# A change to a kernel

A Trainium2 kernel in raw Bass. Each change is traced through the code before it is run; then its result is given, and at the end why.

## The inputs

From the reference program:

~~~python
D_MODEL = 1024
BATCH = 1
SEQ = 512
DEPTH = 1
DEC_BATCH = 8
DEC_SEQ = 4
PAST_LEN = 1024
PAGE_SIZE = 128
MIX_WIDTH = D_MODEL
N_HEADS = 8
HEAD_DIM = 64
N_KV_HEADS = 4
KV_GROUP = N_HEADS // N_KV_HEADS
ATT_WIDTH = N_HEADS * HEAD_DIM
KV_WIDTH = N_KV_HEADS * HEAD_DIM
MOBA_BLOCK = 256
MOBA_TOP_K = 3
Q_BLOCK = 32
GM_WIDTH = MIX_WIDTH - ATT_WIDTH
GM_GROUPS = 8
GM_GROUP_DIM = GM_WIDTH // GM_GROUPS
GM_CHUNK = 128
IN_COLS = ATT_WIDTH + 2 * KV_WIDTH + ATT_WIDTH + 3 * GM_WIDTH
NORM_EPS = 1e-6
LN_EPS = 1e-5
kernel_name = "hymba_moba_gmlp_decoder_step"
_drawn_inputs = setup_inputs
def setup_inputs(seed: int = 0) -> dict:
    key = jax.random.key(seed)
    ks = jax.random.split(key, 14)
    n_pages = PAST_LEN // PAGE_SIZE
    n_used = DEC_BATCH * n_pages
    n_phys = n_used + max(1, n_used // 4)
    nrm = jax.random.normal
    page_table = jax.random.permutation(ks[4], n_phys)[:n_used].reshape(DEC_BATCH, n_pages).astype(jnp.int32)
    return {
        "x_prompt": nrm(ks[0], (BATCH, SEQ, D_MODEL), jnp.float32),
        "x_sample": nrm(ks[1], (DEC_BATCH, DEC_SEQ, D_MODEL), jnp.float32),
        "cache_k": nrm(ks[2], (DEPTH, n_phys, PAGE_SIZE, N_KV_HEADS, HEAD_DIM), jnp.float32),
        "cache_v": nrm(ks[3], (DEPTH, n_phys, PAGE_SIZE, N_KV_HEADS, HEAD_DIM), jnp.float32),
        "page_table": page_table,
        "g_pre": 1.0 + 0.05 * nrm(ks[5], (DEPTH, D_MODEL), jnp.float32),
        "w_in": nrm(ks[6], (DEPTH, D_MODEL, IN_COLS), jnp.float32) * D_MODEL ** -0.5,
        "g_sgu": 1.0 + 0.05 * nrm(ks[7], (DEPTH, GM_WIDTH), jnp.float32),
        "w_spatial": nrm(ks[8], (DEPTH, GM_GROUPS, GM_CHUNK, GM_CHUNK), jnp.float32) * GM_CHUNK ** -0.5,
        "b_spatial": 1.0 + 0.1 * nrm(ks[9], (DEPTH, GM_GROUPS, GM_CHUNK), jnp.float32),
        "w_out": nrm(ks[10], (DEPTH, MIX_WIDTH, D_MODEL), jnp.float32) * MIX_WIDTH ** -0.5,
        "g_post": 1.0 + 0.05 * nrm(ks[11], (DEPTH, D_MODEL), jnp.float32),
    }
def setup_inputs(seed=0):
    import zlib
    import numpy as np
    out = dict(_drawn_inputs(seed))
    spreads = {}
    factors = {}
    for name, (base, spread) in spreads.items():
        noise = np.random.default_rng([zlib.crc32(name.encode()), seed]).standard_normal(out[name].shape)
        drawn = base * np.exp(spread * noise) if base else spread * noise
        out[name] = __import__('jax').numpy.asarray(drawn.astype(out[name].dtype))
    for name, factor in factors.items():
        out[name] = (out[name] * factor).astype(out[name].dtype)
    return out
~~~

## The kernel

This version passes the check below. Parts that the changes do not touch are left out, as marked.

~~~python
from contextlib import ExitStack
import concourse.bass as bass
from concourse import mybir
fp32 = mybir.dt.float32
f32r = mybir.dt.float32r
bf16 = mybir.dt.bfloat16
i32 = mybir.dt.int32
ALU = mybir.AluOpType
ACT = mybir.ActivationFunctionType
AX = mybir.AxisListType
P = 128
D = 1024
KD = D // P
SEQ, DEC_B, DEC_T = 512, 8, 4
SMP = DEC_B * DEC_T
TOK = SEQ + SMP
HALVES = [slice(0, SEQ // 2), slice(SEQ // 2, TOK)]
WIDE = TOK - SEQ // 2
MIX_COLS = [slice(0, SEQ // 2), slice(SEQ // 2, SEQ)]
HEADS, KVH, HD = 8, 4, 64
KVW = KVH * HD
PAGE, PAGES = 128, 8
BLOCK = 256
NBLK = PAGE * PAGES // BLOCK
GRP, GCH = 8, 64
NEG = -1.0e30
RMS_EPS, LN_EPS = 1e-6, 1e-5
QSCALE = HD ** -0.5
Q_T, K_T, V_T, GA_T, U_T, VS_T, GG_T = 0, 4, 6, 8, 12, 16, 20
ORDER = ([("q", j, Q_T + j) for j in range(4)] + [("k", j, K_T + j) for j in range(2)]
# ... lines 31 to 33 left out
NT = len(ORDER)
TILE_OF = {(kind, j): n for n, (kind, j, _) in enumerate(ORDER)}
OUT_CHUNKS = [(hf, kp) for hf in range(2) for kp in range(4)]
NW = NT + len(OUT_CHUNKS)
# ... lines 38 to 76 stand in the diff
    first = 30
    for h in range(first, 2 * NT):
        u = h - first
        if h in [2 * TILE_OF["gg", gp] + 3 for gp in range(3)]:
            after(h, ("SP", (h - 3) // 2 - TILE_OF["gg", 0]))
        if u < len(UNITS):
            after(h, ("PSC", u), ("PN", u))
# ... lines 84 to 106 left out
T_OF, T_FREED_BY = {}, []
# ... lines 108 to 111 left out
    T_OF[_s] = len(T_FREED_BY)
    T_FREED_BY.extend(_by)
def freed(uses, n):
    return uses[n], sum(x == uses[n] for x in uses[:n + 1])
Z_FREED_BY = [{"q": "dve", "k": "dve", "v": "act", "vs": "act", "u": "act", "ga": "dve", "gg": "dve"}[kind]
              for kind, _, _ in ORDER for _ in range(2)]
HALF_BEFORE = {}
# ... lines 119 to 121 left out
    HALF_BEFORE[_s] = _h
# ... lines 123 to 125 left out
def lo_by(n):
    return "pool" if n < 2 or 13 <= n <= NT else "dve"
# ... lines 128 to 131 left out
def w_load_count(n):
    return sum(16 if 2 * m < NT else 32 for m in range(n // 2 % 2, n // 2 + 1, 2) if m)
def position(kind):
# ... lines 135 to 144 stand in the diff
          b_spatial, w_out, g_post, y_prompt, y_sample, k_prompt, v_prompt, k_sample, v_sample,
          sgu_sample):
    n_phys = cache_k.shape[1]
# ... lines 148 to 155 left out
    with ExitStack() as ctx:
        def sem(name):
            return ctx.enter_context(nc.semaphore(name))
# ... lines 159 to 163 left out
        def place(name, shape, dt, at):
            return nc.alloc_sbuf_tensor_at(name, shape, dt, offset=at)
        R_H = region(2 * KD * TOK * 4)
        act_hi = place("act_hi", [P, KD, TOK], f32r, R_H)
        act_lo = place("act_lo", [P, KD, TOK], f32r, R_H + KD * TOK * 4)
# ... lines 169 to 179 stand in the diff
        w_hi = place("w_hi", [P, 2, D], f32r, R_W + 16384)
        w_lo = place("w_lo", [P, 2, D], f32r, R_W + 24576)
        R_Q = region(32768)
        x_sb = place("x_sb", [P, TT, D], fp32, R_Q)
        xn = place("xn", [P, 3, D], fp32, R_Q + 20480)
        q_st = place("q_st", [P, HEADS, SEQ], f32r, R_Q)
        k_hi = place("k_hi", [P, KVH, SEQ], f32r, R_Q + 16384)
        k_lo = place("k_lo", [P, KVH, SEQ], f32r, R_Q + 24576)
# ... lines 188 to 190 left out
        R_V = region(4096 + 8192 + 10240)
# ... lines 192 to 196 left out
        v_st = place("v_st", [P, 4, KVH, 2 * HD], f32r, R_V + 4096)
        vn = place("vn", [P, TT, 512], fp32, R_V + 12288)
        VW = KVW + 2
        R_P = 24576 + 4 * 4 * VW * 4
        R_D = region(R_P + 4096 + 4096)
        k_ring = place("k_ring", [P, 2, 4, KVW], fp32, R_D)
        x_sq = place("x_sq", [P, D], fp32, R_D + 8192)
# ... lines 204 to 212 stand in the diff
        probs = place("probs", [P, 2, 2, SEQ], fp32, R_D)
        pT_hi = place("pT_hi", [P, 2, 4, 2, P], f32r, R_D + 8192)
        pT_lo = place("pT_lo", [P, 2, 4, 2, P], f32r, R_D + 16384)
        y_sb = place("y_sb", [P, TT, D], fp32, R_D)
# ... lines 217 to 223 stand in the diff
            for d in shape[1:]:
                size *= d
            return place(name, shape, dt, region(-(-size * (2 if dt == bf16 else 4) // 32) * 32))
        ident = small("ident", [P, P])
# ... lines 228 to 235 left out
        R_O = region(2048)
        o_tmp = place("o_tmp", [HD, 2, 256], fp32, R_O)
# ... lines 238 to 251 left out
        q_s = small("q_s", [P, 4, SMP])
        att_s = q_s
        kv_s = small("kv_s", [SMP, 514])
        R_OD = region(1024)
        od = place("od", [P, KVW], fp32, R_OD)
        k_own = place("k_own", [SMP, 8, SMP], fp32, R_OD)
# ... lines 258 to 270 left out
        x_ss, x_sd, x_rs = stat[:, 0:5], stat[:, 5:10], stat[:, 10:15]
# ... lines 272 to 278 left out
        def psum(name, cols):
            return ctx.enter_context(nc.psum_tensor(name, [P, cols], fp32))
        Z = [psum("Z0", 512), psum("Z1", 512)]
# ... lines 282 to 288 stand in the diff
        x_in = [sem(f"x_in{t}") for t in range(TT)]
        xr_in = [sem(f"xr_in{t}") for t in range(TT)]
        gpre_in, wsp_in, b_in, gsgu_in, pages_in, gpost_in = (
            sem(n) for n in ("gpre_in", "wsp_in", "b_in", "gsgu_in", "pages_in", "gpost_in"))
        w_in_s = [sem("w_in0"), sem("w_in1")]
# ... lines 294 to 304 stand in the diff
        ug_done = sem("ug_done")
        x_std = sem("x_std")
        xn_done = sem("xn_done")
        xt_full = sem("xt_full")
        x_hi = sem("x_hi")
        x_split = sem("x_split")
# ... lines 311 to 313 left out
        z_free = {"act": sem("z_free_act"), "dve": sem("z_free_dve")}
        z_hi = sem("z_hi")
        t_full = sem("t_full")
# ... lines 317 to 323 stand in the diff
        dsc, down, own_taken = sem("dsc"), sem("down"), sem("own_taken")
        d_bias = sem("d_bias")
        d_exp = sem("d_exp")
        dpv = sem("dpv")
        od_done = sem("od_done")
# ... lines 329 to 335 left out
        o_hi = sem("o_hi")
        att_done = sem("att_done")
# ... lines 338 to 351 left out
            return k_ring[:, m % 2, :, :] if m % 4 < 2 else k_ring2[:, m % 2, :, :]
        def bank_free(eng, n):
# ... lines 354 to 363 stand in the diff
            return zga[:, k, cs] if k < KVH else zgg[:, k - KVH, cs]
        def mix_ready(eng, k, half):
            eng.wait_ge(z_full, 2 * NT - 1 + half)
            if k < KVH:
                eng.wait_ge(att_done, 4 * k + 2 + 2 * half)
# ... lines 369 to 391 left out
            return (w_hi if hi else w_lo)[:, n % 2, :]
        block = ctx.enter_context(nc.Block())
# ... lines 394 to 400 stand in the diff
                    for n in (2 * m - 4, 2 * m - 3):
                        sp.wait_ge(w_split[lo_by(n)], lo_count(n))
                    if 2 * (m - 2) >= NT:
                        sp.wait_ge(ys, m - 1 - NT // 2)
                if 2 * m < NT:
                    col = ORDER[2 * m][2] * P
                    dst, src = w_raw[:, m % 2, :].rearrange("p (k c) -> p k c", k=KD), w_in_v[:, :, col:col + 2 * P]
# ... lines 408 to 446 left out
            queue = []
            for m in range(2, NW // 2):
                queue.append((2 * (2 * m - 4) + 0.1 if 2 * m < NT + 6 else 2 * NT + 1, load_w, m))
            for m in range(4, 16):
# ... lines 451 to 457 stand in the diff
            queue.sort(key=lambda q: q[0])
            rest_at = HALF_BEFORE["PSC", 15] + 0.7
# ... lines 460 to 478 left out
        def _(pool):
            count = [0]
            def link(ins):
                count[0] += 1
                ins.then_inc(pool_step, 1)
                pool.wait_ge(pool_step, count[0])
# ... lines 485 to 491 left out
            pool.wait_ge(pool_step, 6)
            def select(t, pattern, op, fill, base, mult):
# ... lines 494 to 499 stand in the diff
            for c in range(KVH):
                for r in range(2):
                    m = own_mask[32 * c:32 * c + 32, r, :].rearrange("p (b t) -> p b t", t=DEC_T)
# ... lines 503 to 507 left out
            select(bd_mask[:, :, :], [[-4, DEC_B], [0, DEC_T]], ALU.is_ge, 0.0, 0, 1)
            select(bd_mask[:, :, :], [[4, DEC_B], [0, DEC_T]], ALU.is_ge, 0.0, 3, -1)
            for n in range(1, 4):
# ... lines 511 to 519 stand in the diff
                    .then_inc(w_split["pool"], 1)
            split_lo(0)
            split_lo(1)
            pool.wait_ge(xn_done, 2 * TT)
            nc.gpsimd.memset(v_ring[:, :, :, KVW:VW], 1.0).then_inc(ones_made, 1)
            pool.dma_start(wsp[:, :, :], w_spatial[0].rearrange("g t s -> t g s")).then_inc(wsp_in, 16)
            pool.wait_ge(wsp_in, 16)
            nc.gpsimd.affine_select(out=wsp[:, :, :], in_=wsp[:, :, :], pattern=[[0, GRP], [-1, P]],
                                    compare_op=ALU.is_ge, fill=0.0, base=0, channel_multiplier=1)\
# ... lines 529 to 549 stand in the diff
                    src = kvn[:, tt % 2, :] if tt < 4 else kv_s[:, :]
                    pool.wait_ge(t_free["act"], freed(T_FREED_BY, T_OF[s])[1])
                    landed = stored_kv[tt % 2] if tt < 4 else stored_kvs
                    pool.dma_start(kv_rows(k_prompt, k_sample, tt), src[:, 0:KVW]).then_inc(landed, 16)
                    pool.dma_start(kv_rows(v_prompt, v_sample, tt), src[:, KVW:2 * KVW]).then_inc(landed, 16)
# ... lines 555 to 564 left out
                elif kind == "LNM":
                    tt = s[1]
                    R = ROWS[tt]
# ... lines 568 to 581 left out
        def _(act):
            chain = [0]
            def link(ins):
                chain[0] += 1
                ins.then_inc(act_chain, 1)
                act.wait_ge(act_chain, chain[0])
# ... lines 588 to 594 left out
            def x_stats(tt):
                R = ROWS[tt]
# ... lines 597 to 604 left out
            for s in SCHEDULE:
                kind = s[0]
                if kind == "XT":
                    tt = s[1]
                    R = ROWS[tt]
# ... lines 610 to 623 left out
                elif kind == "Z":
                    n, half = s[1], s[2]
                    h = 2 * n + half
                    what, j, _ = ORDER[n]
                    if half == 0 and n >= 1:
                        split_hi(n + 1)
                    cols = HALVES[half]
# ... lines 631 to 645 stand in the diff
                        if n == TILE_OF["vs", 0] and half == 0:
                            act.wait_ge(t_full, T_OF["WT",] + 2)
# ... lines 648 to 654 stand in the diff
                        if g >= 2:
                            act.wait_ge(z_free["dve"], freed(Z_FREED_BY, GATE_HALVES[g - 2])[1])
                        nc.scalar.activation(th[:, g % 2, 0:wide], bank[:, 0:wide], ACT.Tanh, scale=0.5).then_inc(z_hi, 1)
# ... lines 658 to 661 left out
                elif kind == "KVN":
                    n, tt = T_OF[s], s[1]
                    R = ROWS[tt]
# ... lines 665 to 668 left out
                    if tt < 4:
                        act.wait_ge(t_free["act"], freed(T_FREED_BY, n)[1])
                        nc.scalar.activation(v_st[:, tt, :, 0:HD], kvn[:, tt % 2, KVW:].rearrange("p (h d) -> p h d", h=KVH), ACT.Copy)\
                            .then_inc(vst_hi, 1)
# ... lines 673 to 681 stand in the diff
                        cs = slice(n * P, (n + 1) * P)
                        nc.scalar.activation(pd[:, cs], S[:, cs], ACT.Exp, bias=bbias[:, n // 2, n % 2:n % 2 + 1])
# ... lines 684 to 690 left out
                elif kind == "VSN":
                    tt = s[1]
                    R = ROWS[tt]
# ... lines 694 to 728 left out
                elif kind == "ATT":
                    u = s[1]
# ... lines 731 to 737 stand in the diff
                    nc.scalar.activation(act_hi[:, k, MIX_COLS[half]], mixed(k, MIX_COLS[half]), ACT.Copy).then_inc(mix_hi, 1)
                elif kind == "YF":
# ... lines 740 to 745 left out
                elif kind in ("Y", "YS", "YH", "Y2"):
                    for c in OUT_SPLITS.get(s, []):
                        split_hi(NT + c)
                    def squares(hf, tt):
# ... lines 750 to 756 left out
                        R = ROWS[tt]
# ... lines 758 to 763 left out
                    elif kind == "Y2":
                        tt = s[1]
                        R = ROWS[tt]
# ... lines 767 to 771 left out
        def _(dve):
            chain = [0]
            def link(ins):
                chain[0] += 1
                ins.then_inc(dve_chain, 1)
                dve.wait_ge(dve_chain, chain[0])
# ... lines 778 to 781 left out
            def x_norm(tt):
                R = ROWS[tt]
                dve.wait_ge(x_std, tt + 1)
                link(nc.vector.reciprocal(x_rs[0:R, tt:tt + 1], x_sd[0:R, tt:tt + 1]))
                if tt >= 3:
# ... lines 787 to 793 stand in the diff
                if kind == "XT":
# ... lines 795 to 801 stand in the diff
                        dve.wait_ge(x_hi, 2 * tt + 2 if tt == 4 else 2 * tt + kk + 1)
                        nc.vector.tensor_tensor(act_lo[:, 4 * kk:4 * kk + 4, tokens(tt)],
                                                X_BANK[tt][kk][:, 0:4 * R].rearrange("p (k t) -> p k t", k=4),
                                                act_hi[:, 4 * kk:4 * kk + 4, tokens(tt)].bitcast(fp32), ALU.subtract)\
                            .then_inc(x_split, 1)
# ... lines 807 to 812 left out
                elif kind == "ZE":
                    n, half = s[1], s[2]
                    h = 2 * n + half
                    what, j, _ = ORDER[n]
                    cols = HALVES[half]
                    wide = cols.stop - cols.start
                    bank, half0 = Z[h % 2], SEQ // 2
# ... lines 820 to 840 stand in the diff
                        dst = zga if what == "ga" else zgg
                        dve.wait_ge(z_hi, 12 + g + 1)
                        if g == 0:
                            dve.wait_ge(t_full, T_OF["VSN", 4] + 1)
# ... lines 845 to 864 left out
                elif kind == "KVN":
                    tt = s[1]
                    if tt < 4:
                        dve.wait_ge(vst_hi, tt + 1)
                        nc.vector.tensor_tensor(v_st[:, tt, :, HD:], kvn[:, tt % 2, KVW:].rearrange("p (h d) -> p h d", h=KVH),
                                                v_st[:, tt, :, 0:HD].bitcast(fp32), ALU.subtract).then_inc(vst_done, 1)
                elif kind == "KTR":
                    m = s[1]
                    dve.wait_ge(k_in[m % 4], 64 * (m // 4 + 1))
                    if m >= 4:
# ... lines 875 to 889 stand in the diff
                    link(nc.vector.tensor_reduce(omax, own_s[:, :, :], AX.X, ALU.max))
                elif kind == "DSM":
                    r = s[1]
                    dve.wait_ge(dsc, 4 * r + 4)
# ... lines 894 to 953 left out
                elif kind == "VSN":
                    tt, n = s[1], T_OF[s]
                    R = ROWS[tt]
# ... lines 957 to 969 left out
                elif kind == "LNM":
                    tt = s[1]
                    R = ROWS[tt]
# ... lines 973 to 983 left out
                elif kind == "PN":
                    u = s[1]
                    keys = P * (UNITS[u][1] + 1)
                    for g in range(2):
                        dve.wait_ge(p_exp, 2 * u + g + 1)
                        link(nc.vector.reciprocal(rsum[:, u % 2, g:g + 1], psums[:, u % 2, g:g + 1]))
                        part = probs[:, u % 2, g, 0:keys]
                        nc.vector.tensor_scalar(part, part, rsum[:, u % 2, g:g + 1], 0.5, ALU.mult, ALU.mult).then_inc(p_norm, 1)
                elif kind == "PTR":
                    u, n = s[1], T_OF[s]
                    blocks = UNITS[u][1] + 1
                    for g in range(2):
                        dve.wait_ge(pT_hi_done, 2 * u + g + 1)
                        nc.vector.tensor_tensor(pT_lo[:, u % 2, 0:blocks, g, :],
                                                T[(n + g) % 2][:, 0:blocks * P].rearrange("p (j q) -> p j q", q=P),
                                                pT_hi[:, u % 2, 0:blocks, g, :].bitcast(fp32), ALU.subtract)\
                            .then_inc(t_free["dve"], 1)
                elif kind == "ATT":
                    u = s[1]
# ... lines 1003 to 1013 stand in the diff
                    dve.wait_ge(b_in, 32)
                    if gp:
                        dve.wait_ge(sp_done, gp)
                    nc.vector.tensor_tensor(sp_sum[:, :].rearrange("p (c t) -> p c t", t=P), T[n % 2][:, :].rearrange("p (c t) -> p c t", t=P),
                                                 b_bc[:, gp, :].unsqueeze(1).broadcast_to([P, 4, P]), ALU.add).then_inc(t_free["dve"], 1)
# ... lines 1019 to 1021 left out
                elif kind == "SPS":
# ... lines 1023 to 1025 left out
                    src = T[n % 2][:, 0:4 * SMP].rearrange("p (g b t) -> p g b t", g=4, t=DEC_T)
# ... lines 1027 to 1049 left out
                elif kind in ("Y", "YS", "YH", "Y2"):
                    for c in OUT_SPLITS.get(s, []):
                        split_lo(NT + c)
                    def scaled(hf, tt, n):
                        R = ROWS[tt]
# ... lines 1055 to 1066 left out
                    elif kind == "Y2":
                        tt = s[1]
                        n = TT + Y_ORDER.index(tt)
                        R = ROWS[tt]
# ... lines 1071 to 1074 left out
                        for hf in range(2):
                            cs = slice(hf * 512, (hf + 1) * 512)
                            dve.wait_ge(y_out, n + 1 if hf else tt + 1)
                            nc.vector.scalar_tensor_tensor(y_sb[0:R, tt, cs], y_sb[0:R, tt, cs], y_rs[0:R, tt:tt + 1],
                                                           x_res[0:R, tt, cs], ALU.mult, ALU.add).then_inc(y_done, 1)
        @block.tensor
        def _(pe):
            mm = nc.tensor.matmul
# ... lines 1083 to 1090 stand in the diff
                    pe.wait_ge(xn_done, 2 * tt + kk + 1)
                    for k in range(4):
                        last = nc.tensor.transpose(X_BANK[tt][kk][:, k * R:(k + 1) * R],
                                                   xn[0:R, tt % 3, (4 * kk + k) * P:(4 * kk + k + 1) * P], ident[0:R, 0:R])
                    last.then_inc(xt_full, 1)
            def project(hf, tt, kp, first, end):
                R = ROWS[tt]
                for e in range(2):
# ... lines 1099 to 1102 left out
                    last = mm(Y[hf][tt][0:R, :], act_hi[:, k, tokens(tt)], wl, start=False, stop=(end and e == 1))
                return last
            for s in SCHEDULE:
# ... lines 1106 to 1140 left out
                elif kind == "KVN":
# ... lines 1142 to 1146 left out
                    for j in range(4):
                        last = turn(n, j * P, kv32[:, j, tokens(tt)], P, ROWS[tt])
                    last.then_inc(t_full, 1)
                elif kind == "DSC":
# ... lines 1151 to 1169 stand in the diff
                                last = mm(O[0][32 * c:32 * c + 32, r * SMP:(r + 1) * SMP], q_own[:, r, c, e, :, :].rearrange("p b q -> p (b q)"), k_own[:, 2 * c + e, :],
                                          start=(e == 0), stop=(e == 1))
                    last.then_inc(down, 1)
                elif kind == "DPT":
                    r = s[1]
                    pe.wait_ge(d_exp, r + 1)
                    for e in range(2):
                        bank_free(pe, n + e)
                        for j in range(4):
                            last = turn(n + e, j * P, pd[:, (4 * e + j) * P:(4 * e + j + 1) * P], P, P)
# ... lines 1180 to 1203 left out
                elif kind == "DOT":
# ... lines 1205 to 1207 left out
                    for c in range(2):
                        last = turn(n, c * P, od[:, c * P:(c + 1) * P], P, P)
                    last.then_inc(t_full, 1)
                elif kind == "VSN":
# ... lines 1212 to 1215 left out
                    for j in range(4):
                        last = turn(n, j * P, zvs[:, j, tokens(tt)], P, ROWS[tt])
                    last.then_inc(t_full, 1)
                elif kind == "PSC":
# ... lines 1220 to 1227 stand in the diff
                    for g in range(2):
                        if u:
                            pe.wait_ge(p_exp, 2 * u - 1 + g)
# ... lines 1231 to 1235 left out
                elif kind == "PTR":
                    u = s[1]
                    for g in range(2):
                        pe.wait_ge(p_norm, 2 * u + g + 1)
                        bank_free(pe, n + g)
                        for j in range(UNITS[u][1] + 1):
                            last = turn(n + g, j * P, probs[:, u % 2, g, j * P:(j + 1) * P], P, P)
                        last.then_inc(t_full, 1)
                elif kind == "PPV":
                    u = s[1]
                    kvh, i = UNITS[u]
                    by, count = freed(T_FREED_BY, T_OF["PTR", u] + 1)
                    pe.wait_ge(t_free[by], count)
# ... lines 1249 to 1261 stand in the diff
                    gp = s[1]
                    bank_free(pe, n)
                    pe.wait_ge(vn_done, TT)
                    for c in range(4):
                        for e in range(2):
                            g = 2 * gp + e
                            last = mm(T[n % 2][e * HD:(e + 1) * HD, c * P:(c + 1) * P], vn[:, c, g * GCH:(g + 1) * GCH], wspT[:, g, :], start=True, stop=True)
# ... lines 1269 to 1322 left out
def kernel(**inputs):
# ... lines 1324 to 1328 left out
    for name in _INS:
        a = np.ascontiguousarray(inputs[name])
        arrays[f"in_{name}"] = a
        args.append(nc.dram_tensor(f"in_{name}", a.shape, mybir.dt.from_np(a.dtype), kind="ExternalInput").ap())
# ... lines 1333 to 1337 left out
~~~

## The check

Each version is built for the chip and then run in the instruction-level simulator with its race detector on. The run must end, and the outputs must be finite and agree with the reference within bounds. A version can fail by a data race, a semaphore race, a deadlock, NaN or inf, wrong values, a read of memory that it has not written, or a refusal by the build. The simulator fills memory that was never written with NaN and refuses most reads of bytes that still belong to an earlier tile.

## Change 1, to the kernel above

~~~diff
--- before.py
+++ after.py
@@ -38,39 +38,41 @@
 TT = 5
 ROWS = [P] * 4 + [SMP]
 Y_ORDER = [4, 0, 1, 2, 3]
+WARM = 2
 UNITS = [(kvh, i) for kvh in range(KVH) for i in range(4)]
 def schedule():
     s = [("XT", tt) for tt in range(TT)] + [("Z", 0, 0), ("ZE", 0, 0), ("Z", 0, 1), ("ZE", 0, 1)]
     side = {}
     def after(n, *steps):
         side.setdefault(n, []).extend(steps)
-    for m, h in enumerate((2, 4, 5, 7, 9, 10, 11, 13, 14, 16, 17, 18, 21, 22, 23, 25)):
+    for m, h in enumerate((3, 4, 5, 6, 9, 10, 11, 12, 15, 16, 17, 18, 21, 22, 23, 24)):
         after(h, ("KTR", m))
     after(5, ("WT",))
     after(6, ("WB",))
-    for u, h in enumerate((9, 9, 11, 14, 20, 20, 23, 26)):
-        after(h, ("DSC", u))
+    after(8, ("DSC", 0), ("DSC", 1))
+    after(12, ("KOW",))
+    after(13, ("DSC", 2), ("DSC", 3), ("DOWN",))
+    after(14, ("OWN",), ("DSM", 0))
+    after(16, ("DEX", 0))
     after(16, ("KVN", 4), ("KVN", 0))
     for n in range(3):
         after(17 + n, ("KVN", 1 + n))
-    after(17, ("DOWN",))
-    after(18, ("DSM", 0))
-    after(19, ("DEX", 0))
-    after(20, ("DPT", 0))
-    for pg in range(8):
-        after(21 + pg * 7 // 8, ("DPV", 0, pg))
-    after(26, ("DSM", 1))
-    after(27, ("DEX", 1))
-    after(28, ("DOD", 0))
-    after(29, ("DOT", 0))
+    after(18, ("DPT", 0))
+    after(20, ("DSC", 4), ("DSC", 5), ("DPV", 0, 0), ("DPV", 0, 1))
+    after(22, ("DPV", 0, 2), ("DPV", 0, 3))
+    after(24, ("DPV", 0, 4), ("DPV", 0, 5))
+    for n, h in enumerate((24, 25, 27, 28, 29)):
+        after(h, ("VSN", n))
+    after(25, ("DSC", 6), ("DSC", 7), ("DPV", 0, 6), ("DPV", 0, 7))
+    after(26, ("DSM", 1), ("DOD", 0))
+    after(27, ("DOT", 0))
+    after(28, ("DEX", 1))
     after(29, ("DPT", 1))
-    for n in range(TT):
-        after(24 + n, ("VSN", n))
-    after(29, ("LN",))
+    after(30, ("LN",))
     for n, tt in enumerate((4, 0, 1, 2, 3)):
         after(31 + 2 * n, ("LNM", tt))
     for pg in range(8):
-        after(30 + pg, ("DPV", 1, pg))
+        after(31 + pg // 2 * 2, ("DPV", 1, pg))
     after(38, ("DOD", 1))
     after(39, ("DOT", 1))
     after(42, ("AS",))
@@ -135,10 +137,6 @@
     return {s: n for n, s in enumerate(s for s in SCHEDULE if s[0] == kind)}
 MIX_N = position("MIX")
 LNM_N = position("LNM")
-def o_bank(u):
-    return u % 2 if HALF_BEFORE["PPV", u] > HALF_BEFORE["DOD", 1] + 1 else 0
-def o_bank_before(u):
-    return [v for v in range(u) if o_bank(v) == o_bank(u)][-1:]
 def tokens(tt):
     return slice(tt * P, tt * P + ROWS[tt])
 def build(nc, x_prompt, x_sample, cache_k, cache_v, page_table, g_pre, w_in, g_sgu, w_spatial,
@@ -169,11 +167,13 @@
         ZB = 4 * TOK * 4
         R_Z = region(3 * ZB)
         zu = place("zu", [P, 4, TOK], fp32, R_Z)
-        qbd = [place("qbd0", [P, 4, KVH, 2, 32], fp32, R_Z), place("qbd1", [P, 4, KVH, 2, 32], fp32, R_Z + ZB // 2)]
+        qbd = place("qbd", [P, 2, 4, KVH, 2, 32], fp32, R_Z)
         zvs = place("zvs", [P, 4, TOK], fp32, R_Z + ZB)
         zga = place("zga", [P, 4, TOK], fp32, R_Z + ZB)
         kv32 = place("kv32", [P, 4, TOK], fp32, R_Z + 2 * ZB)
         zgg = place("zgg", [P, 4, TOK], fp32, R_Z + 2 * ZB)
+        g_row = place("g_row", [1, D], fp32, R_Z + ZB)
+        ones_row = place("ones_row", [1, P], fp32, R_Z + ZB + 4096)
         wsp = place("wsp", [P, GRP, P], fp32, R_Z + ZB)
         R_W = region(16384 + 16384)
         w_raw = place("w_raw", [P, 2, 2 * D], fp32, R_W)
@@ -204,9 +204,6 @@
         k_ring2 = place("k_ring2", [P, 2, 4, KVW], fp32, R_V + 12288)
         kT = place("kT", [P, 2, 2, 4, 8, 32], fp32, R_D + 8192)
         v_ring = place("v_ring", [P, 4, 4, VW], fp32, R_D + 24576)
-        qk_hi = place("qk_hi", [P, 2, SEQ], f32r, R_D + R_P)
-        qk_lo = place("qk_lo", [P, 2, SEQ], f32r, R_D + R_P + 4096)
-        g_pre_bc = place("g_pre_bc", [P, D], fp32, R_D + 24576)
         pd = place("pd", [P, PAGE * PAGES], fp32, R_D + R_P)
         pdT = place("pdT", [P, 4, 8, 32], fp32, R_D + R_P + 4096)
         q_own = place("q_own", [32, 2, KVH, 2, 4, 8], fp32, R_D + R_P)
@@ -217,7 +214,6 @@
         g_post_bc = place("g_post_bc", [P, D], fp32, R_D + 24576)
         b_bc = place("b_bc", [P, 4, P], fp32, R_D + 28672)
         th = place("th", [P, 2, WIDE], fp32, R_D + R_P)
-        att = place("att", [P, 2, P], fp32, R_D + R_P + 2304)
         sp_sum = place("sp_sum", [P, 512], fp32, R_D + R_P + 4096)
         def small(name, shape, dt=fp32):
             size = 1
@@ -282,7 +278,9 @@
         T = [psum("T0", 512), psum("T1", 512)]
         S = psum("S", 1024)
         O = [psum("O0", 512), psum("O1", 512)]
-        X_BANK = [[S[:, 0:512], S[:, 512:1024]], [O[0][:, :], O[1][:, :]], [T[0][:, :], T[1][:, :]],
+        def o_at(u, rows, cols):
+            return O[0][rows, 256 * (u % 2) + cols.start:256 * (u % 2) + cols.stop]
+        X_BANK = [[S[:, 0:512], S[:, 512:1024]], [O[0][:, :], O[1][:, :]], [O[0][:, :], O[1][:, :]],
                   [S[:, 0:512], S[:, 512:1024]], [Z[1][:, 0:256], Z[1][:, 256:512]]]
         Y = [[Z[0][:, :], S[:, 0:512], S[:, 512:1024], Z[1][:, :], O[0][:, :]],
              [T[1][:, :], O[1][:, :], Z[0][:, :], S[:, 0:512], T[0][:, :]]]
@@ -294,11 +292,11 @@
         w_first = [sem("w_first0"), sem("w_first1")]
         k_in = [sem(f"k_in{n}") for n in range(4)]
         v_in = [sem(f"v_in{n}") for n in range(4)]
-        staged = [sem(f"staged{n}") for n in range(6)]
         stored_kv = [sem("stored_kv0"), sem("stored_kv1")]
         stored_kvs = sem("stored_kvs")
         stored, stored_sgu = sem("stored"), sem("stored_sgu")
         consts_made = sem("consts_made")
+        g_full = sem("g_full")
         pool_step = sem("pool_step")
         wsp_masked = sem("wsp_masked")
         vn_done = sem("vn_done")
@@ -317,7 +315,7 @@
         t_free = {"act": sem("t_free_act"), "dve": sem("t_free_dve")}
         vst_hi, vst_done = sem("vst_hi"), sem("vst_done")
         rep_done = sem("rep_done")
-        qbd_done = sem("qbd_done")
+        qbd_done, qbd_act = sem("qbd_done"), sem("qbd_act")
         kt_done = sem("kt_done")
         ones_made = sem("ones_made")
         k_own_done = sem("k_own_done")
@@ -354,10 +352,16 @@
             if n >= 2:
                 by, count = freed(T_FREED_BY, n - 2)
                 eng.wait_ge(t_free[by], count)
+            else:
+                eng.wait_ge(xn_done, 2 * TT)
         def z_bank_free(eng, h):
             if h >= 2:
                 by, count = freed(Z_FREED_BY, h - 2)
                 eng.wait_ge(z_free[by], count)
+        def qbd_block(x, g, e):
+            frm = g * HD + e * 32
+            to = qbd[32 * x:32 * x + 32, :, :, :, e, 8 * x:8 * x + 8].rearrange("p r b k (t g) -> p k (r b) t g", g=2)[:, :, :, :, g]
+            return to, q_s[frm:frm + 32, :, :].rearrange("p k (b t) -> p k b t", t=DEC_T)
         def y_src(hf, tt):
             return Y[hf][tt] if tt < 4 else y_sum[:, hf, :]
         def mixed(k, cs):
@@ -394,7 +398,7 @@
         @block.sync
         def _(sp):
             sp.dma_start(x_sb[:, 0, :], x_src[0]).then_inc(x_in[0], 16)
-            sp.dma_start(g_pre_bc[:, :], g_pre[0:1, :].broadcast_to([P, D])).then_inc(gpre_in, 16)
+            sp.dma_start(g_row[:, :], g_pre[0:1, :]).then_inc(gpre_in, 16)
             sp.dma_start(x_sb[:, 1, :], x_src[1]).then_inc(x_in[1], 16)
             def load_w(m):
                 if m >= 2:
@@ -451,7 +455,7 @@
                 queue.append((HALF_BEFORE["KTR", m - 4] + 0.5, load_k, m))
             for m in range(16):
                 if m < 4:
-                    queue.append((14.8 + m, load_v, m))
+                    queue.append((16.8 + m, load_v, m))
                 else:
                     step = ("DPV", (m - 4) // 8, (m - 4) % 8)
                     queue.append((HALF_BEFORE[step] + 0.6, load_v, m))
@@ -494,6 +498,7 @@
                 link(nc.gpsimd.affine_select(out=t, in_=t, pattern=pattern, compare_op=op, fill=fill,
                                              base=base, channel_multiplier=mult))
             select(ident[:, :], [[-1, P]], ALU.not_equal, 1.0, 0, 1)
+            nc.gpsimd.memset(ones_row[:, :], 1.0)
             nc.gpsimd.memset(rank4[:, 0:1], 1.0).then_inc(consts_made, 1)
             select(ident_h[:, :], [[-1, P]], ALU.not_equal, 1.0, 0, 1)
             select(causal[:, :], [[-1, P]], ALU.is_ge, NEG, 0, 1)
@@ -511,9 +516,7 @@
                 nc.gpsimd.memset(rank4[:, n:n + 1], float(n + 1))
             nc.gpsimd.memset(st[:, :], 0.0)
             nc.gpsimd.memset(kv_s[:, 512:514], 1.0)
-            for r in range(2):
-                ins = nc.gpsimd.memset(qbd[r][:, :, :, :, :], 0.0)
-            ins.then_inc(consts_made, 1)
+            nc.gpsimd.memset(qbd[:, :, :, :, :, :].rearrange("p r b k e c -> p (r b k e c)"), 0.0).then_inc(consts_made, 1)
             def split_lo(n):
                 pool.wait_ge(w_hi_done, split_count(n))
                 nc.gpsimd.tensor_tensor(w_split_tile(False, n), w_tile(n), w_split_tile(True, n).bitcast(fp32), ALU.subtract)\
@@ -529,21 +532,7 @@
                 .then_inc(wsp_masked, 1)
             for s in SCHEDULE:
                 kind = s[0]
-                if kind == "ZE" and ORDER[s[1]][0] in ("q", "k") and s[2] == 1:
-                    n = s[1]
-                    what, j, _ = ORDER[n]
-                    pool.wait_ge(z_free["dve"], freed(Z_FREED_BY, 2 * n + 1)[1])
-                    for e in range(2):
-                        rows, of = slice(e * HD, (e + 1) * HD), slice(0, HD)
-                        lo_rows = slice(HD, P)
-                        if what == "q":
-                            pool.dma_start(q_st[of, 2 * j + e, :], qk_hi[rows, n % 2, :]).then_inc(staged[n], 16)
-                            pool.dma_start(q_st[lo_rows, 2 * j + e, :], qk_lo[rows, n % 2, :]).then_inc(staged[n], 16)
-                        else:
-                            for half in (of, lo_rows):
-                                pool.dma_start(k_hi[half, 2 * j + e, :], qk_hi[rows, n % 2, :]).then_inc(staged[n], 16)
-                                pool.dma_start(k_lo[half, 2 * j + e, :], qk_lo[rows, n % 2, :]).then_inc(staged[n], 16)
-                elif kind == "Z" and s[2] == 0 and s[1] >= 1 and lo_by(s[1] + 1) == "pool":
+                if kind == "Z" and s[2] == 0 and s[1] >= 1 and lo_by(s[1] + 1) == "pool":
                     split_lo(s[1] + 1)
                 elif kind == "KVN":
                     tt = s[1]
@@ -631,15 +620,27 @@
                     wide = cols.stop - cols.start
                     bank, half0 = Z[h % 2], SEQ // 2
                     act.wait_ge(z_full, h + 1)
-                    if what in ("q", "k"):
-                        if n >= 2:
-                            act.wait_ge(staged[n - 2], 64 if n - 2 < 4 else 128)
-                        if what == "k":
-                            link(nc.scalar.activation(kv32[:, j, cols], bank[:, 0:wide], ACT.Copy))
-                        elif half == 1:
+                    if what == "q":
+                        if half == 1:
                             link(nc.scalar.activation(q_s[:, j, :], bank[:, half0:wide], ACT.Copy, scale=QSCALE))
-                        nc.scalar.activation(qk_hi[:, n % 2, half * half0:(half + 1) * half0], bank[:, 0:half0], ACT.Copy,
-                                             scale=QSCALE if what == "q" else 1.0).then_inc(z_hi, 1)
+                        for e in range(2):
+                            ins = nc.scalar.activation(q_st[0:HD, 2 * j + e, half * half0:(half + 1) * half0],
+                                                       bank[e * HD:(e + 1) * HD, 0:half0], ACT.Copy, scale=QSCALE)
+                        ins.then_inc(z_hi, 1)
+                        if (n, half) == (3, 1):
+                            act.wait_ge(consts_made, 2)
+                            for x in (2, 3):
+                                for g in range(2):
+                                    for e in range(2):
+                                        ins = nc.scalar.activation(*qbd_block(x, g, e), ACT.Copy)
+                            ins.then_inc(qbd_act, 1)
+                    elif what == "k":
+                        link(nc.scalar.activation(kv32[:, j, cols], bank[:, 0:wide], ACT.Copy))
+                        for e in range(2):
+                            for to in range(2):
+                                ins = nc.scalar.activation(k_hi[to * HD:(to + 1) * HD, 2 * j + e, half * half0:(half + 1) * half0],
+                                                           bank[e * HD:(e + 1) * HD, 0:half0], ACT.Copy)
+                        ins.then_inc(z_hi, 1)
                     elif what == "v":
                         nc.scalar.activation(kv32[:, 2 + j, cols], bank[:, 0:wide], ACT.Copy).then_inc(z_free["act"], 1)
                     elif what == "vs":
@@ -648,7 +649,7 @@
                         nc.scalar.activation(zvs[:, j, cols], bank[:, 0:wide], ACT.Gelu_apprx_tanh).then_inc(z_free["act"], 1)
                     elif what == "u":
                         if half == 0:
-                            act.wait_ge(dsc, 4 if j < 2 else 8)
+                            act.wait_ge(dsc, 8 if j else 4)
                         nc.scalar.activation(zu[:, j, cols], bank[:, 0:wide], ACT.Gelu_apprx_tanh).then_inc(z_free["act"], 1)
                     else:
                         g = GATE_HALVES.index(h)
@@ -673,9 +674,6 @@
                 elif kind == "DEX":
                     r = s[1]
                     act.wait_ge(d_bias, r + 1)
-                    if r == 0:
-                        act.wait_ge(staged[4], 128)
-                        act.wait_ge(staged[5], 128)
                     if r:
                         act.wait_ge(t_full, T_OF["DPT", r - 1] + 3)
                     for n in range(8):
@@ -731,7 +729,7 @@
                     act.wait_ge(ppv, u + 1)
                     if u >= 2:
                         act.wait_ge(att_done, u - 1)
-                    nc.scalar.activation(o_tmp[:, u % 2, :], O[o_bank(u)][HD:P, 0:256], ACT.Copy).then_inc(o_hi, 1)
+                    nc.scalar.activation(o_tmp[:, u % 2, :], o_at(u, slice(HD, P), slice(0, 256)), ACT.Copy).then_inc(o_hi, 1)
                 elif kind == "MIX":
                     k, half = s[1], s[2]
                     mix_ready(act, k, half)
@@ -787,7 +785,7 @@
                     dve.wait_ge(xt_full, 2 * tt - 4)
                 for kk in range(2):
                     cs = slice(kk * 512, (kk + 1) * 512)
-                    nc.vector.scalar_tensor_tensor(xn[0:R, tt % 3, cs], x_sb[0:R, tt, cs], x_rs[0:R, tt:tt + 1], g_pre_bc[0:R, cs],
+                    nc.vector.scalar_tensor_tensor(xn[0:R, tt % 3, cs], x_sb[0:R, tt, cs], x_rs[0:R, tt:tt + 1], T[kk][0:R, :],
                                                    ALU.mult, ALU.mult).then_inc(xn_done, 1)
             for s in SCHEDULE:
                 kind = s[0]
@@ -795,7 +793,7 @@
                     tt = s[1]
                     R = ROWS[tt]
                     if tt == 0:
-                        dve.wait_ge(gpre_in, 16)
+                        dve.wait_ge(g_full, 2)
                         x_norm(0)
                         x_norm(1)
                     for kk in range(2):
@@ -820,21 +818,21 @@
                     if what in ("q", "k"):
                         cs = slice(half * half0, (half + 1) * half0)
                         dve.wait_ge(z_hi, h + 1)
-                        ins = nc.vector.scalar_tensor_tensor(qk_lo[:, n % 2, cs], bank[:, 0:half0], QSCALE if what == "q" else 1.0,
-                                                             qk_hi[:, n % 2, cs].bitcast(fp32), ALU.mult, ALU.subtract)
+                        for e in range(2):
+                            src = bank[e * HD:(e + 1) * HD, 0:half0]
+                            if what == "q":
+                                ins = nc.vector.scalar_tensor_tensor(q_st[HD:P, 2 * j + e, cs], src, QSCALE,
+                                                                     q_st[0:HD, 2 * j + e, cs].bitcast(fp32), ALU.mult, ALU.subtract)
+                                continue
+                            for to in (slice(0, HD), slice(HD, P)):
+                                ins = nc.vector.tensor_tensor(k_lo[to, 2 * j + e, cs], src, k_hi[to, 2 * j + e, cs].bitcast(fp32), ALU.subtract)
                         ins.then_inc(z_free["dve"], 1)
-                        if n in (3, 4) and half == 1:
-                            if n == 3:
-                                dve.wait_ge(consts_made, 2)
-                            for r in range(2):
-                                for x in (0, 1) if n == 3 else (2, 3):
-                                    rows = slice(32 * x, 32 * x + 32)
-                                    for g in range(2):
-                                        for e in range(2):
-                                            frm = g * HD + e * 32
-                                            to = qbd[r][rows, :, :, e, 8 * x:8 * x + 8].rearrange("p b k (t g) -> p k b t g", g=2)[:, :, :, :, g]
-                                            src = q_s[frm:frm + 32, :, 16 * r:16 * r + 16].rearrange("p k (b t) -> p k b t", t=DEC_T)
-                                            ins = nc.vector.tensor_copy(to, src)
+                        if (n, half) == (3, 1):
+                            dve.wait_ge(consts_made, 2)
+                            for x in (0, 1):
+                                for g in range(2):
+                                    for e in range(2):
+                                        ins = nc.vector.tensor_copy(*qbd_block(x, g, e))
                             ins.then_inc(qbd_done, 1)
                     elif what in ("ga", "gg"):
                         g = GATE_HALVES.index(h)
@@ -875,15 +873,16 @@
                         dve.wait_ge(dsc, m // 2 - 1)
                     nc.vector.transpose(kT[:, m // 2 % 2, m % 2, :, :, :].rearrange("p q a j -> p (q a j)"),
                                         k_slot(m).rearrange("p q c -> p (q c)")).then_inc(kt_done, 1)
-                elif kind == "DOWN":
-                    dve.wait_ge(t_free["act"], freed(T_FREED_BY, T_OF["KVN", 4])[1])
-                    nc.vector.transpose(k_own[:, :, :].rearrange("p a t -> p (a t)"), kv_s[:, 0:KVW]).then_inc(k_own_done, 1)
-                    dve.wait_ge(qbd_done, 2)
-                    for n in range(6):
-                        dve.wait_ge(staged[n], 64 if n < 4 else 128)
+                elif kind == "KOW":
+                    dve.wait_ge(z_hi, 12)
+                    for b in range(4):
+                        nc.vector.tensor_copy(k_own[:, :, :].rearrange("p (j b) t -> p b j t", b=4)[:, b, :, :],
+                                              kv32[32 * b:32 * b + 32, 0:2, SEQ:TOK]).then_inc(k_own_done, 1)
+                    dve.wait_ge(qbd_done, 1)
                     for r in range(2):
                         nc.vector.tensor_copy(q_own[:, r, :, :, :, :].rearrange("p c e b q -> p (c e) b q"),
-                                              qbd[r][0:32, :, :, :, 0:8].rearrange("p b c e q -> p (c e) b q")).then_inc(k_own_done, 1)
+                                              qbd[0:32, r, :, :, :, 0:8].rearrange("p b c e q -> p (c e) b q")).then_inc(k_own_done, 1)
+                elif kind == "OWN":
                     dve.wait_ge(down, 1)
                     nc.vector.tensor_tensor(own_s[:, :, :], O[0][:, 0:2 * SMP].rearrange("p (r x) -> p r x", r=2), own_mask[:, :, :], ALU.add).then_inc(own_taken, 1)
                     dve.wait_ge(own_taken, 1)
@@ -1003,11 +1002,11 @@
                     kvh, i = UNITS[u]
                     dve.wait_ge(o_hi, u + 1)
                     for g in range(2):
-                        link(nc.vector.tensor_tensor(att[g * HD:(g + 1) * HD, u % 2, :], O[o_bank(u)][0:HD, g * P:(g + 1) * P],
+                        link(nc.vector.tensor_tensor(o_at(u, slice(g * HD, (g + 1) * HD), slice(0, P)), o_at(u, slice(0, HD), slice(g * P, (g + 1) * P)),
                                                      o_tmp[:, u % 2, g * P:(g + 1) * P], ALU.add))
                     dve.wait_ge(z_free["dve"], freed(Z_FREED_BY, 2 * TILE_OF["ga", kvh] + i // 2)[1])
                     part = zga[:, kvh, i * P:(i + 1) * P]
-                    nc.vector.tensor_tensor(part, part, att[:, u % 2, :], ALU.mult).then_inc(att_done, 1)
+                    nc.vector.tensor_tensor(part, part, o_at(u, slice(0, P), slice(0, P)), ALU.mult).then_inc(att_done, 1)
                 elif kind == "SP":
                     gp, n = s[1], T_OF[s]
                     dve.wait_ge(t_full, n + 1)
@@ -1083,8 +1082,15 @@
             def turn(n, col, in_, rows, out_rows):
                 return nc.tensor.transpose(T[n % 2][0:out_rows, col:col + rows], in_, ident[0:rows, 0:rows])
             pe.wait_ge(consts_made, 1)
+            for _ in range(WARM):
+                mm(Z[0][:, 0:P], ident[:, :], ident[:, :], start=True, stop=True)
+            pe.wait_ge(gpre_in, 16)
+            for kk in range(2):
+                mm(T[kk][:, :], ones_row[:, :], g_row[:, 512 * kk:512 * kk + 512], start=True, stop=True).then_inc(g_full, 1)
             def turn_x(tt):
                 R = ROWS[tt]
+                if tt == 2:
+                    pe.wait_ge(x_split, 4)
                 if tt == 3:
                     pe.wait_ge(x_split, 2)
                 for kk in range(2):
@@ -1151,19 +1157,19 @@
                     u = s[1]
                     r, b = u // 4, u % 4
                     if u == 0:
-                        pe.wait_ge(qbd_done, 2)
+                        pe.wait_ge(qbd_done, 1)
+                        pe.wait_ge(qbd_act, 1)
                     pe.wait_ge(kt_done, 2 * u + 2)
                     if r:
                         pe.wait_ge(d_exp, r)
                     for e in range(2):
                         for c in range(KVH):
-                            last = mm(S[32 * c:32 * c + 32, b * 256:(b + 1) * 256], qbd[r][:, b, c, e, :],
+                            last = mm(S[32 * c:32 * c + 32, b * 256:(b + 1) * 256], qbd[:, r, b, c, e, :],
                                       kT[:, u % 2, :, :, 2 * c + e, :].rearrange("p h q j -> p (h q) j"),
                                       start=(e == 0), stop=(e == 1))
                     last.then_inc(dsc, 1)
                 elif kind == "DOWN":
-                    pe.wait_ge(qbd_done, 2)
-                    pe.wait_ge(k_own_done, 3)
+                    pe.wait_ge(k_own_done, 6)
                     for r in range(2):
                         for e in range(2):
                             for c in range(KVH):
@@ -1220,8 +1226,7 @@
                     u = s[1]
                     kvh, i = UNITS[u]
                     if i == 0:
-                        pe.wait_ge(staged[kvh], 64)
-                        pe.wait_ge(staged[4 + kvh // 2], 128)
+                        pe.wait_ge(z_free["dve"], 12)
                     if u == 0:
                         pe.wait_ge(d_exp, 2)
                     keys = max(2 * P, P * (i + 1))
@@ -1249,13 +1254,11 @@
                     if u == 0:
                         pe.wait_ge(vst_done, 4)
                         pe.wait_ge(own_taken, 1)
-                    for v in o_bank_before(u):
-                        pe.wait_ge(att_done, v + 1)
-                    if o_bank(u) and not o_bank_before(u):
-                        pe.wait_ge(od_done, 2)
+                    if u >= 2:
+                        pe.wait_ge(att_done, u - 1)
                     for j in range(i + 1):
                         for e, part in enumerate((pT_hi, pT_lo)):
-                            last = mm(O[o_bank(u)][:, 0:256], v_st[:, j, kvh, :], part[:, u % 2, j, :, :].rearrange("p g q -> p (g q)"),
+                            last = mm(o_at(u, slice(0, P), slice(0, 256)), v_st[:, j, kvh, :], part[:, u % 2, j, :, :].rearrange("p g q -> p (g q)"),
                                       start=(j == 0 and e == 0), stop=(j == i and e == 1))
                     last.then_inc(ppv, 1)
                 elif kind == "SP":
~~~

### Trace

1. Hunks in order.
- Schedule: KTR, DSC, DOWN, DSM, DEX, DPT, DPV, DOD, DOT, VSN and LN move; KOW and OWN are new; `WARM = 2`. `o_bank` and `o_bank_before` go.
- Buffers: `qbd` becomes one tensor at R_Z; `g_row` and `ones_row` go at R_Z+ZB; `qk_hi`, `qk_lo`, `g_pre_bc` and `att` go.
- PSUM: `o_at` gives two halves of O[0]; `X_BANK[2]` moves from T to O.
- Semaphores: `staged` goes; `g_full` and `qbd_act` come. `bank_free` gains an `xn_done` wait for n<2.
- SP loads one row of g_pre, and first V loads move to 16.8. Pool sets `ones_row` and one `qbd`, and loses the staging DMAs.
- ACT and DVE write `q_st`, `k_hi`, `k_lo` directly and share the `qbd` copies. The u wait is `8 if j else 4`.
- KOW fills `k_own` from `kv32`. ATT works in place. PE warms up, broadcasts g, and changes its `turn_x`, DSC, DOWN, PSC and PPV waits.

2. g broadcast. Pool sets `ones_row`, then `rank4` increments `consts_made`. A later memset's completion on every core follows that core's earlier share, and each core owns its partitions. PE waits `gpre_in` 16, writes T[0] and T[1] and raises `g_full` to 2; DVE waits 2. In `x_norm` the operands are `x_sb` (SBUF), T[kk] (PSUM) and a pointer scalar: one PSUM tensor input, legal. `g_row` takes 4096 bytes and `ones_row` 512, inside ZB = 8704. The wsp load overlays `g_row`, after `pool.wait_ge(xn_done, 2 * TT)`, which follows both broadcasts.

3. Is T overwritten while g is read? Real T users with n<2 wait `xn_done` 10 in `bank_free`. XT no longer uses T: tile 2 takes O[0], O[1]. `pe.wait_ge(x_split, 4)` covers tiles 0 and 1, and tile 1 was the previous user. DVE can reach 4 from tile 1's own transposes, so no cycle forms. Warm matmuls write Z[0] before Z(0,0), on the same PE queue.

4. `q_st` aliases `x_sb`. First trip: ACT writes it after `z_full` 1. PE passed XT 4 first, with `pe.wait_ge(xn_done, 2 * tt + kk + 1)` = 10, so DVE has finished with `x_sb`. `k_hi` and `k_lo` reach into `xn`, whose transposes precede the first `z_full` increment on PE. ACT's own reads of `x_sb` for its statistics lie earlier on its FIFO, each followed by `link`'s wait.

5. Count `z_hi`: one per q/k half, h=0..11, total 12. Gates still wait `12 + g + 1`. DVE waits h+1, then reads a bank ACT has left, and increments `z_free["dve"]` once. Twelve such halves make PSC's wait of 12 exact. For q, DVE writes rows 64..127 from the bank and rows 0..63 of `q_st`; for k, both row halves. Each has just one SBUF input, so the different-quadrant hazard does not arise.

6. `qbd` is 2·4·4·2·32·4 = 8192 bytes, below 8704. `qbd_block` merges (r b): r stride 1024, b stride 256, so 8 steps of 256 are exact. DVE writes x=0,1 and ACT x=2,3, each after `consts_made` 2. q_s is complete by `z_hi` 8 and through `link` on ACT. DSC 0 waits both semaphores.

7. Does zu overwrite live `qbd`? zu row 0 is bytes 0..2175, inside r=0: wait 4. Row 1 ends at 4351, past 4096, hence wait 8. Could KOW's read of `qbd` be later than dsc 4? KTR 7 precedes KOW, so dsc alone does not order it. DEX 0, at half 16 on ACT, waits `d_bias`, which follows OWN's dependence on DOWN, and DOWN waits `k_own_done` 6. That closes it if u comes after half 16; ORDER's lines are left out, but VSN at 24 and the passing u waits fit u starting near 24.

8. KOW. `k_own[p, 4j+b, t]` gets channel 128j+32b+p, the same as the transpose of chunk a=4j+b. Four increments plus two for `q_own` give 6, as DOWN waits. `kv32` is written through `link` before `z_hi` 12. `q_own` lies under pd; DEX 0 comes after DOWN through OWN.

9. Deadlock hunt. KTR 4 (half 9) needs dsc 1, from half 8. KTR 6 (11) needs 2. KTR 8 (15) needs 3, from 13. KTR 12 (21) needs 5, from 20. KTR 14 (23) needs 6. DSC 7 (25) needs `kt_done` 16, from 24. DSM 1 (26) needs dsc 8; DEX 1 is 28, DPT 1 is 29, PSC 0 is 30 with `d_exp` 2. DPV(0,4) at 24 follows a reload queued at about 20.6. No cycle appears.

10. ATT and PPV. PPV(u) writes O[0] half u%2 and waits `att_done` u-1, so unit u-2 is finished. Bytes are disjoint from unit u-1. Could PE write while ACT or DVE reads unit u-1 in the same bank? The Trainium skill's PSUM page makes that a collision by bank × quadrant. The old bank-0 path waited `att_done` u. What remains is the `t_free` wait on PTR(u): if ATT(u-1) stands before PTR(u) on DVE, its FIFO orders them. The lines that place PTR, PPV and ATT are left out, so this neither closes nor becomes certain.

11. Within ATT: g=0 is in place over columns 0..127, rows 0..63. g=1 reads columns 128..255, rows 0..63, and writes rows 64..127. ACT already copied those rows, as `o_hi` shows. Each instruction has one PSUM input. The final multiply follows `link`. `start=True` clears bank bits, but the earlier group is complete on PE, so its data stands. O[1] stays with the decode accumulation, which explains the dropped `od_done` wait.

12. Weighing. Counts, aliases and operands agree. The riskiest access is PPV(u) beside ATT(u-1) in O[0]; only the PTR(u) `t_free` wait, through DVE order, could close it at bank level. No printed line proves a conflict. The forecast leans to a pass, with a bank race as the main alternative.

Verdict before the run: it passes the check (chance of passing: 60 in 100).

### Result

The version failed with a data race.

~~~text
PsumBankConflict: PSUM bank conflict (core 0): PE WRITE(O0) and the earlier DVE READ(O0) both use PSUM bank 6, partitions 0-31, and nothing orders them: the earlier instruction is DVE instruction #215 and engine PE is only synchronized with DVE instructions through #211.
Prior Instruction I-3349 : DVE TensorTensor wait:S[z_free_dve]>=13 out=[dt.float32@zga_54_set:[[2176, 128], [1, 128]]] in=[dt.float32@zga_54_set:[[2176, 128], [1, 128]], dt.float32@O0_set:[[512, 128], [1, 128]]] op=AluOpType.mult  update:S[att_done]++1
Current Instruction I-5129 :  PE Matmult wait:S[t_free_dve]>=13 out=[dt.float32@O0_set+256:[[512, 128], [1, 256]]] in=[dt.float32r@pT_hi_87_set+1024:[[2048, 128], [1, 256]], dt.float32r@v_st_76_set:[[2048, 128], [1, 128]]] start_tensor_calc=True stop_tensor_calc=False tile_size=(128, 128) tile_position=(0, 0) 
~~~

## Trying a fix

Step 10 named this fault. I-5129 is PPV 1 writing O0 from column 256; I-3349 is ATT 0's closing multiply, DVE #215. The `t_free_dve` wait of 13 covers DVE only through #211. PPV u must wait for `att_done` u, since both halves share one bank.

~~~diff
--- before.py
+++ after.py
@@ -1255,6 +1255,6 @@
                         pe.wait_ge(vst_done, 4)
                         pe.wait_ge(own_taken, 1)
-                    if u >= 2:
-                        pe.wait_ge(att_done, u - 1)
+                    if u:
+                        pe.wait_ge(att_done, u)
                     for j in range(i + 1):
                         for e, part in enumerate((pT_hi, pT_lo)):
~~~

After `att_done` u, every ACT and DVE access by ATT(u-1) to O[0] is over, and ACT's next read waits for `ppv`. The removed `o_bank` code used the same wait while consecutive units shared bank 0, so a deadlock there is unlikely. Later units now wait one unit sooner, and their left-out placement is a risk. The last unit also moves from O[1] to O[0], so a left-out wait before the output matmuls could expose another bank conflict. Chance of passing: 82 in 100.

The patched version failed with a data race.

~~~text
PsumBankConflict: PSUM bank conflict (core 0): PE WRITE(O0) and the earlier DVE WRITE(O0) both use PSUM bank 6, partitions 0-31, and nothing orders them: the earlier instruction is DVE instruction #402 and engine PE is only synchronized with DVE instructions through #399. Two engines may not access one 2048-byte PSUM bank within the same 32-partition quadrant at the same time, reads included and whether or not their bytes overlap (here partitions 0-63 on DVE and 0-31 on PE): the bank is one single-ported RAM per partition and the hardware does not arbitrate. On trn2 the NEFF runs to completion and NRT reports TRAINIUM_NC_ERROR_TYPE_PSUM_COLLISION (NRT_EXEC_COMPLETED_WITH_ERR, code 1004), a colliding read can return corrupted data and a colliding Activation or DVE write is mostly dropped; measured for every pairing of a PE write, an Activation read or write and a DVE read or write in one block, clean across quadrants and across banks. Order the two with a semaphore wait, or put them on different banks. (neuron-cc's scheduler fences such pairs, in a pass concourse does not run; Tile se
~~~

### A second try, on top of the first

The run shows the first fault is gone; another that it hid now shows. DVE #402 writes O0 on partitions 0-63, the shape of an ATT sum for g=0. The PE write covers partitions 0-31. The message is cut before its instruction lines, so this is likely `Y[0][4]`, the 32-row sample tile, which is `O[0]`. Before the change, the last unit, 15, used O[1] and only unit 14 had to leave O[0]. `o_at` now puts unit 15 in O[0], so #402 is likely its sum, past the #399 that PE knows. A repair must give this early tile a finished bank. O[1] ends with DOD 1, whose `od` PE transposes in DOT. `Y[1][1]` used O[1] after unit 15 in the passing kernel, so its order already fits O[0]. Swapping the two banks adds no wait.

~~~diff
--- before.py
+++ after.py
@@ -283,6 +283,6 @@
         X_BANK = [[S[:, 0:512], S[:, 512:1024]], [O[0][:, :], O[1][:, :]], [O[0][:, :], O[1][:, :]],
                   [S[:, 0:512], S[:, 512:1024]], [Z[1][:, 0:256], Z[1][:, 256:512]]]
-        Y = [[Z[0][:, :], S[:, 0:512], S[:, 512:1024], Z[1][:, :], O[0][:, :]],
-             [T[1][:, :], O[1][:, :], Z[0][:, :], S[:, 0:512], T[0][:, :]]]
+        Y = [[Z[0][:, :], S[:, 0:512], S[:, 512:1024], Z[1][:, :], O[1][:, :]],
+             [T[1][:, :], O[0][:, :], Z[0][:, :], S[:, 0:512], T[0][:, :]]]
         x_in = [sem(f"x_in{t}") for t in range(TT)]
         xr_in = [sem(f"xr_in{t}") for t in range(TT)]
~~~

The sample tile then starts in O[1], free since DOD 1, and `Y[1][1]` keeps the order that protected unit 15's bank before the change. No count, size or wait changes, so a new deadlock is not expected. The risk is a left-out line that names O[0] or O[1] directly, or an output write other than the one inferred from the cut message. Both seem less likely than a pass. Chance of passing: 84 in 100.

The patched version passed the check.

The run confirms the two edits together in the simulator; the patched version was not run on a chip. The wait on `att_done` u cures the first conflict and gives up overlap between PPV(u) and ATT(u-1). The swap of `Y[0][4]` and `Y[1][1]` was not run alone. That unit 15 used O[1] before the change, and that its order protected `Y[1][1]`, are guesses at left-out lines. Packed outputs in O[0] stay.

## Why change 1 failed

The rule is in the message and in the Trainium skill's PSUM page, which counts by bank × quadrant, not by column. Before the change, a PPV waited `att_done, v + 1` for the previous unit v of the same bank, and a neighbouring unit was either that unit or in the other bank. The wait that replaced it only finishes unit u-2.

The second run showed the same rule at the next user of the bank. An output tile in `Y` may take over an O bank only when every ScalarE and VectorE access of the last unit to the quadrants that the tile writes is ordered before TensorE's first write there. Moving all units to O[0] likely changed which unit is last in it, while `Y` kept its banks. That `Y[0][4]` was the writer is likely, since its output lines are left out; the run that passed with the banks swapped agrees.

A chip would be harmed whenever two such accesses overlap: error 1004, wrong reads and mostly dropped DVE writes.

The trace in hindsight. Step 10 asked the right question, cited the bank rule and noted that "The old bank-0 path waited `att_done` u". It then left the matter open on the possibility that ATT(u-1) might stand before PTR(u) on DVE, and step 12 turned this into a pass with "No printed line proves a conflict".

The case u = 1 was never traced. The remaining wait, `freed(T_FREED_BY, T_OF["PTR", u] + 1)`, names nothing of ATT(0). The two-deep `probs`, `pT_hi` and `o_tmp` allow neighbouring units to overlap, and the removed lines gave either another bank or a wait on the neighbour. Those printed facts made the conflict the stronger forecast.

The trace also never followed O[0] past the last unit to its next user in `Y`. The printed table showed `Y[0][4]` in O[0], and the dropped `o_bank` was the cue to recheck it.

Step 12's sentence "Counts, aliases and operands agree" was no evidence here, since the fault was a removed wait. The recounts in steps 5, 6 and 8 hold: 12 `z_hi`, 8192 bytes of `qbd`, 6 `k_own_done`.

To carry over. When alternating buffers are packed into column halves of one PSUM bank, list the waits removed with the second bank, and require an order between each new TensorE write and the ScalarE and VectorE accesses of the neighbouring half in the quadrants they share, starting with u = 1. Then follow the bank past its last unit and require the same order for its next user.
